# A change to a kernel

A Trainium2 kernel in Tile. Each change is traced through the code before it is run; then its result is given, and at the end why.

## The inputs

From the reference program:

~~~python
D_MODEL = 1024
BATCH = 1
SEQ = 256
DEPTH = 2
GRID_W = 64
CTX_LEN = 256
EPS = 1e-6
ROPE_BASE = 10000.0
A_HEADS = 8
A_KV_HEADS = 2
A_HEAD_DIM = 64
A_WINDOW = 128
A_BLOCK = 128
A_Q = A_HEADS * A_HEAD_DIM
A_KV = A_KV_HEADS * A_HEAD_DIM
A_OUT = A_Q
B_HEADS = 8
B_Q_RANK = 256
B_KV_RANK = 128
B_NOPE_DIM = 64
B_ROPE_DIM = 32
B_V_DIM = 64
B_QBLOCK = 128
B_OUT = B_HEADS * B_V_DIM
C_HEADS = 4
C_KEY_DIM = 64
C_VAL_DIM = 128
C_GATE_RANK = 16
C_GATE_TAU = 16.0
C_CHUNK = 64
C_QK = C_HEADS * C_KEY_DIM
C_V = C_HEADS * C_VAL_DIM
C_OUT = C_V
FFN_DIM = 2816
CONV_W = 3
IN_DIM = A_Q + 2 * A_KV + B_Q_RANK + B_KV_RANK + B_ROPE_DIM + 2 * C_QK + 2 * C_V + 2 * C_GATE_RANK + 3 * D_MODEL
kernel_name = 'hybrid_dit_gqa_mla_gla_convffn'
_drawn_inputs = setup_inputs
def setup_inputs(seed: int = 0) -> dict:
    key = jax.random.key(seed)
    ks = jax.random.split(key, 28)
    L, D = DEPTH, D_MODEL
    def nrm(k, shape, scale):
        return jax.random.normal(k, shape, jnp.float32) * scale
    def gain(k, shape):
        return 1.0 + 0.1 * jax.random.normal(k, shape, jnp.float32)
    return {
        'x': nrm(ks[0], (BATCH, SEQ, D), 1.0),
        'c': nrm(ks[1], (BATCH, D), 1.0),
        'ctx': nrm(ks[2], (BATCH, CTX_LEN, D), 1.0),
        'c_ctx': nrm(ks[3], (D,), 1.0),
        'w_mod': nrm(ks[4], (L, D, 6 * D), 0.5 * D ** -0.5),
        'b_mod': nrm(ks[5], (L, 6 * D), 0.02),
        'norm_mix': gain(ks[6], (L, D)),
        'norm_ffn': gain(ks[7], (L, D)),
        'w_in': nrm(ks[8], (L, D, IN_DIM), D ** -0.5),
        'a_sink': nrm(ks[9], (L, A_HEADS), 0.5),
        'b_q_norm': gain(ks[10], (L, B_Q_RANK)),
        'b_kv_norm': gain(ks[11], (L, B_KV_RANK)),
        'b_w_uq': nrm(ks[12], (L, B_Q_RANK, B_HEADS * (B_NOPE_DIM + B_ROPE_DIM)), B_Q_RANK ** -0.5),
        'b_w_ukv': nrm(ks[13], (L, B_KV_RANK, B_HEADS * (B_NOPE_DIM + B_V_DIM)), B_KV_RANK ** -0.5),
        'c_w_gate': nrm(ks[14], (L, 2, C_GATE_RANK, C_QK), C_GATE_RANK ** -0.5),
        'c_b_gate': nrm(ks[15], (L, 2, C_QK), 0.02),
        'c_head_norm': gain(ks[16], (L, C_V)),
        'w_br_a': nrm(ks[17], (L, A_OUT, D), A_OUT ** -0.5),
        'w_br_b': nrm(ks[18], (L, B_OUT, D), B_OUT ** -0.5),
        'w_br_c': nrm(ks[19], (L, C_OUT, D), C_OUT ** -0.5),
        'w_out': nrm(ks[20], (L, D, D), D ** -0.5),
        'w_up': nrm(ks[21], (L, D, 2 * FFN_DIM), D ** -0.5),
        'conv_w': nrm(ks[22], (L, CONV_W, 2 * FFN_DIM), CONV_W ** -0.5),
        'conv_b': nrm(ks[23], (L, 2 * FFN_DIM), 0.02),
        'w_down': nrm(ks[24], (L, FFN_DIM, D), FFN_DIM ** -0.5),
        'final_norm': gain(ks[25], (D,)),
    }
def setup_inputs(seed=0):
    import zlib
    import numpy as np
    out = dict(_drawn_inputs(seed))
    spreads = {}
    factors = {'a_sink': 8.0,
     'b_q_norm': 8.0,
     'b_kv_norm': 8.0,
     'c_b_gate': 8.0,
     'c_head_norm': 3.606,
     'conv_b': 6.784}
    for name, (base, spread) in spreads.items():
        noise = np.random.default_rng([zlib.crc32(name.encode()), seed]).standard_normal(out[name].shape)
        drawn = base * np.exp(spread * noise) if base else spread * noise
        out[name] = __import__('jax').numpy.asarray(drawn.astype(out[name].dtype))
    for name, factor in factors.items():
        out[name] = (out[name] * factor).astype(out[name].dtype)
    return out
~~~

## The kernel

This version passes the check below. Parts that the changes do not touch are left out, as marked.

~~~python
import numpy as np
from contextlib import ExitStack
import concourse.bass as bass
from concourse import mybir
F32 = mybir.dt.float32
F32R = mybir.dt.float32r
I32 = mybir.dt.int32
U32 = mybir.dt.uint32
AF = mybir.ActivationFunctionType
ALU = mybir.AluOpType
AX = mybir.AxisListType
PSUM = bass.MemoryType.PSUM
L = 2
D = 1024
KT = 8
T = 256
NTOK = 512
EPS = 1e-6
FT = 22
GROUPS = [(0, 8), (8, 16), (16, 22)]
PPL = 267
O_BMOD, O_NMIX, O_NFFN, O_BQN, O_BKVN, O_CHN, O_CONVW, O_CONVB, O_CBG, O_SINK, O_FIN = 0, 48, 56, 64, 66, 67, 71, 203, 247, 251, 259
LEVELS = [64, 32, 16, 8, 4, 2, 1]
T_CR, T_BQ, T_BKV, T_AK, T_AQ, T_AV, T_G = 0, 3, 5, 6, 7, 11, 12
C_ID, C_TB, C_PERM, C_SEL, C_END = 0, 128, 384, 512, 514
C_COSA, C_SINA = 0, 256
L_MA, L_LV, L_BM, L_END = 0, 256, 256 + 5 * 32, 257 + 5 * 32
def hybrid(nc, tc, I, out, dbg=None, stop=None):
# ... lines 29 to 31 left out
    V, S, G = nc.vector, nc.scalar, nc.gpsimd
    def dump(name, tile_ap):
        if name in dbg:
            nc.sync.dma_start(dbg[name], tile_ap)
    def pool(name, bufs=1):
        return tc.tile_pool(name=name, bufs=bufs, reuse_waits="tile")
    base = es.enter_context(pool("base"))
    small = es.enter_context(pool("small", 2))
    ps = es.enter_context(tc.tile_pool(name="ps", bufs=3, space=PSUM))
    def psum(tag, w=512):
        return ps.tile([128, 512], F32, tag=tag, name="ps_" + tag, bufs=2)[:, :w]
    alt = [0]
    def pair2(tag=None):
        alt[0] ^= tag is None
        return ps.tile([128, 2, 512], F32, tag=tag or "ts"[alt[0]], name="ps_pair", bufs=1)
    def one(w=512):
        return pair2()[:, 0, :w]
    def wtile(name):
        return small.tile([128, 512], F32, tag="w", name=name, bufs=4)
    cst = base.tile([128, C_END], F32, name="cst")
# ... lines 52 to 54 left out
    pp = base.tile([128, L * PPL], F32, name="pp")
    ones = base.tile([128, 128], F32, name="ones")
    MOD = [base.tile([128, 2, 48], F32, name=f"mod{l}") for l in range(L)]
    AB = [base.tile([128, 2, 2, 2, 8], F32, name=f"ab{l}") for l in range(L)]
    MODH = base.tile([128, 2, 2, 48], F32, name="modh")
    idr = base.tile([128, 128], F32R, name="idr")
    mar = base.tile([128, 2, 128], F32R, name="mar")
    nsink = base.tile([128, L, 8], F32, name="nsink")
    sil = base.tile([128, 2, D], F32, name="sil")
    def load_x():
        r = []
        for k in range(KT):
            t = base.tile([128, NTOK], F32, tag=f"x{k}", name="x")
            nc.sync.dma_start(t, I["xT"][k])
            r.append(t)
        return r
    x = []
    V.memset(ones, 1.0)
    def P(l, o, n=1):
        return pp[:, l * PPL + o:l * PPL + o + n]
    wmb = [8]
    def modcol(mp, l, t, both, tags=("wm", "jk")):
        wm = mp.tile([128, D], F32, tag=tags[0], name="wm", bufs={"wm": wmb[0], "q": 2}.get(tags[0], 1))
        nc.sync.dma_start(wm, I["wmod"][l, t])
        for s in range(2 if both else 1):
            jk = mp.tile([128, D], F32, tag=tags[1], name="jk", bufs=1)
            V.scalar_tensor_tensor(out=jk, in0=wm, scalar=1.0, in1=sil[:, s], op0=ALU.mult, op1=ALU.mult,
                                   accum_out=MOD[l][:, s, t:t + 1])
    def modhalf(mp, l, t):
        def step(i, s, hold):
            c = slice(512 * i, 512 * i + 512)
            if s == 0:
                hold["wm"] = mp.tile([128, 512], F32, tag="wm", name="wm", bufs=2)
                nc.sync.dma_start(hold["wm"], I["wmod"][l, t][:, c])
            wm = hold["wm"]
            jk = mp.tile([128, 512], F32, tag="jk", name="jk", bufs=1) if s == 0 else wm
            V.scalar_tensor_tensor(out=jk, in0=wm, scalar=1.0, in1=sil[:, s, c], op0=ALU.mult, op1=ALU.mult,
                                   accum_out=MODH[:, i, s, t:t + 1])
# ... lines 93 to 96 left out
        return r
    def modsum(l, wh, n=2, halves=False):
        c = slice(8 * wh, 8 * wh + 8)
        b = P(l, O_BMOD + 8 * wh, 8).unsqueeze(1).to_broadcast([128, n, 8])
        dst = MOD[l][:, 0:n, c]
        if halves:
            V.tensor_tensor(out=dst, in0=MODH[:, 0, :, c], in1=MODH[:, 1, :, c], op=ALU.add)
        V.tensor_tensor(out=dst, in0=dst, in1=b, op=ALU.add)
    def ab(l, sub, both=True):
        w = P(l, O_NMIX if sub == 0 else O_NFFN, 8)
        for s in range(2 if both else 1):
            V.scalar_tensor_tensor(out=AB[l][:, sub, s, 0], in0=MOD[l][:, s, 8 * (3 * sub + 1):8 * (3 * sub + 1) + 8],
                                   scalar=1.0, in1=w, op0=ALU.add, op1=ALU.mult)
            V.tensor_copy(AB[l][:, sub, s, 1], MOD[l][:, s, 24 * sub:24 * sub + 8])
    def mcol(l, which, s, j):
        return MOD[l][:, s, 8 * which + j:8 * which + j + 1]
    wn = [0]
    lo_mix = [1, 1, 0]
    def lo_on_pool(a, b, c=0):
        lo_mix[:] = [a, b, c]
    rings = [(es.enter_context(pool("ring")), 4)]
    def open_ring(st, name, n):
        rings.append((st.enter_context(pool(name)), n))
        st.callback(rings.pop)
    def load_w(ap, ncols):
        ring, n = next(r for i, r in enumerate(rings) if wn[0] % sum(c for _, c in rings) < sum(c for _, c in rings[:i + 1]))
        raw = ring.tile([128, 512], F32, tag="raw", name="raw", bufs=n)
        nc.sync.dma_start(raw[:, :ncols], ap)
        hi = ring.tile([128, 512], F32R, tag="whi", name="whi", bufs=n)
        lo = ring.tile([128, 512], F32R, tag="wlo", name="wlo", bufs=n)
        S.copy(hi[:, :ncols], raw[:, :ncols])
        wn[0] += 1
        e = G if lo_mix[2] % lo_mix[1] < lo_mix[0] else V
        lo_mix[2] += 1
        e.tensor_tensor(out=lo[:, :ncols], in0=raw[:, :ncols], in1=hi[:, :ncols].bitcast(F32), op=ALU.subtract)
        return hi, lo
    def mm3(o, ah, al, bh, bl, start, stop):
        mm(o, ah, bh, start=start, stop=False)
        mm(o, ah, bl, start=False, stop=False)
        mm(o, al, bh, start=False, stop=stop)
    def unit(ap, ah, al, w, nk=8, c0=0, p=None, pre=None):
        p = psum("mm", w) if p is None else p
        for k0 in range(0, nk, 4):
            n = min(4, nk - k0)
            hi, lo = pre.pop(0) if pre else load_w(ap[:, 128 * k0:128 * (k0 + n)], 128 * n)
            for kk in range(n):
                k = k0 + kk
                c = slice(kk * 128, kk * 128 + 128)
                mm3(p, hi[:, c], lo[:, c], ah[k][:, c0:c0 + w], al[k][:, c0:c0 + w], k == 0, k == nk - 1)
        return p
    def split(src, hi, lo, eng=None):
        S.copy(hi, src)
        (eng or V).tensor_tensor(out=lo, in0=src, in1=hi.bitcast(F32), op=ALU.subtract)
    def rsqrt(ss, n, inv_n):
        v = small.tile([128, 16], F32, tag="rv", name="rv")[:, :n]
        y = small.tile([128, 16], F32, tag="ry", name="ry")[:, :n]
        t = small.tile([128, 16], F32, tag="rt", name="rt")[:, :n]
# ... lines 154 to 179 left out
        parts = [acc, sq] if len(tiles) == KT else [acc]
        hold = {}
        def sums(hook=None):
            p = psum("o")
            hold["b"] = psum("o", w) if w > T else p[:, T:T + w]
            for a in parts:
                for i in range(nt):
                    mm(p[:, i:i + 1], a[:, i * 128:i * 128 + 128], ones[:, 0:1], start=a is acc and i == 0, stop=a is parts[-1] and i == nt - 1)
            if hook:
                hook()
            r, rk = rsqrt(p[:, :nt], nt, 1.0 / nfeat)
            hold["dg"] = dg = wtile("dg")
            for i in range(nt):
                V.tensor_scalar(out=dg[:, 128 * i:128 * i + 128], in0=ident, scalar1=r[:, i:i + 1], scalar2=rk * scale, op0=ALU.mult, op1=ALU.mult)
        def spread():
            mm(hold["b"], ones, hold["dg"][:, :w], start=True, stop=True)
            return hold["b"]
        return sums, spread
    def rms_bcast(tiles, w, nfeat, c0=0, hook=None):
        sums, spread = rms_steps(tiles, w, nfeat, c0)
        sums(hook)
        return spread()
    Hh = [None] * KT
    Hl = [None] * KT
    def hmod(l, sub, k, streams, rb, new=True):
        if streams[0] == 0 and new:
            Hh[k] = base.tile([128, 512], F32R, tag=f"hh{k}", name="hh")
            Hl[k] = base.tile([128, 512], F32R, tag=f"hl{k}", name="hl")
        tt = wtile("ht")
        for i, s in enumerate(streams):
# ... lines 210 to 215 left out
            V.scalar_tensor_tensor(out=Hl[k][:, c], in0=tt[:, r], scalar=b, in1=Hh[k][:, c].bitcast(F32),
                                   op0=ALU.add, op1=ALU.subtract)
    def norm(l, sub, s, new=True, keep=None):
        sums, spread = rms_steps(x, T, D, T * s)
        hold = []
        def second():
            rb = spread()
            if keep is not None:
                S.copy(keep, rb)
                rb = keep
            hold.append(rb)
        return [sums, second] + [lambda k=k: hmod(l, sub, k, [s], hold[0], new) for k in range(KT)]
    def run(steps, i, plan):
        for _ in range(plan.get(i, 0)):
            if steps:
                steps.pop(0)()
    UNITS = {0: 1, 2: 1, 3: 2, 4: 2, 5: 2, 6: 2}
    UP4 = {1: 1, 4: 1, 5: 3, 6: 3, 7: 2}
    FIRST = {0: 1, 2: 1, 3: 2, 4: 2, 5: 2, 6: 2}
    carried = []
    cbs = []
    def sil_load(mp, s):
        cb = mp.tile([128, D], F32, name=f"cb{s}")
        nc.sync.dma_start(cb, I["cb"][:, s])
        S.activation(sil[:, s], cb, AF.Tanh, scale=0.5)
        S.activation(cb, cb, AF.Copy, scale=0.5)
        cbs.append(cb)
    def constants():
        for s in range(2):
            V.scalar_tensor_tensor(out=sil[:, s], in0=sil[:, s], scalar=1.0, in1=cbs[s], op0=ALU.add, op1=ALU.mult)
        S.copy(idr, ident)
        mst = wtile("mst")
        nc.scalar.dma_start(mst[:, :256], I["lvl"][:, L_MA:L_MA + 256])
        S.copy(mar, mst[:, :256].rearrange("p (a b) -> p a b", a=2))
        for l in range(L):
            S.activation(nsink[:, l], P(l, O_SINK, 8), AF.Copy, scale=-1.0)
    def layer(l):
        last = l == L - 1
        lo_on_pool(0, 1)
        W = T if last else NTOK
        NS = W // T
        win = I["win"]
        st = ExitStack()
        def inunit(t, w, p=None, pre=None):
            return unit(win[l, t], Hh, Hl, w, p=p, pre=pre)
        def inload(t):
            return [load_w(win[l, t][:, 512 * i:512 * i + 512], 512) for i in range(2)]
# ... lines 263 to 266 left out
        NU = len(p7)
        with pool(f"mods{l}") as mp:
            if not last:
                cs = mp.tile([128, 2 * KT], F32, name="cs")
# ... lines 271 to 274 left out
                s32 = mp.tile([128, KT, 32], F32, name="s32")
                th = mp.tile([128, 2 * KT], F32, name="thm")
# ... lines 277 to 281 left out
                def mods_sum(k):
                    wm = mp.tile([128, KT, 256], F32, tag="wm0", name="wm0", bufs=4)
# ... lines 284 to 294 left out
                def mods_turn(k):
                    pc = pm[:, 256 * (k % 2):256 * (k % 2) + 4]
                    row = rows.pop(k)
                    for i in range(2):
                        mm(pc[:, 2 * i:2 * i + 2], row[:, 128 * i:128 * i + 128], sel, start=True, stop=True)
                    o = AB[0][:, 0, :, :, k]
                    S.activation(o[:, :, 0], pc[:, 2:4], AF.Identity, scale=P(0, O_NMIX + k), bias=c1[:, k:k + 1])
                    S.activation(o[:, :, 1], pc[:, 0:2], AF.Identity, bias=P(0, O_BMOD + k))
                rows = {}
                rb = rms_bcast(x, NTOK, D, hook=lambda: mods_sum(0))
                c1 = mp.tile([128, KT], F32, name="c1")
# ... lines 306 to 331 left out
        def slot(i, w, dt=F32, name="xs"):
            if last:
                return slots.tile([128, w], dt, tag=f"s{i}", name=name)
            return base.tile([128, NTOK], dt, tag=f"x{i}", name=name)
# ... lines 336 to 338 left out
        cqh = [yb_.tile([128, W], F32R, name=f"cqh{i}") for i in range(2)]
        cql = [yb_.tile([128, W], F32R, name=f"cql{i}") for i in range(2)]
        ckh = yb_.tile([128, NTOK], F32R, name="ckh")
        ckl = yb_.tile([128, NTOK], F32R, name="ckl")
        cgk = yb_.tile([96, NTOK], F32, name="cgk")
        av_ = yb_.tile([128, 4, 2, 2, 64], F32R, name="av")
        def k_tile(n):
            return yb_.tile([128, 2, NTOK], F32R, tag="kh", name="kh")[:n]
        def l_tile(n):
            return yb_.tile([128, 2, NTOK], F32R, tag="kl", name="kl")[:n]
        def q_tile(n):
            return yb_.tile([128, 2, W], F32R, tag="q", name="q", bufs=2)[:n]
        def ytiles(n):
            return ([yb_.tile([128, W], F32R, tag=f"yh{j}", name=n + "h") for j in range(4)],
                    [yb_.tile([128, W], F32R, tag=f"yl{j}", name=n + "l") for j in range(4)])
        with pool(f"c{l}") as cp:
            qk = [cp.tile([128, 2, NTOK], F32, name=f"qk{t}") for t in range(2)]
            lvm = cp.tile([128, L_END - L_LV], F32, name="lvm")
            smask = wtile("smask")
            wgr = wtile("wgr")
            wg = cp.tile([128, 512], F32R, name="wg")
            cg = cp.tile([128, NTOK], F32R, name="cg")
# ... lines 361 to 372 left out
            t1 = small.tile([128, 256], F32, tag="r1", name="t1", bufs=1)
# ... lines 374 to 380 left out
            scr = [cp.tile([128, W], F32, name=f"scr{j}") for j in range(4)]
            def silu(j, p):
                th = cp.tile([128, W], F32, tag="ths", name="ths", bufs=1)
                S.activation(th, p, AF.Tanh, scale=0.5)
                V.scalar_tensor_tensor(out=scr[j], in0=th, scalar=1.0, in1=p, op0=ALU.add, op1=ALU.mult)
            cv = [slot(tt, 512, name="cv") for tt in range(4)]
            vbanks = []
            def load_c(h, half):
                return [load_w(I["wcv"][l, h, i], 512) for i in (2 * half, 2 * half + 1)]
            def values_c(h, half, tag, ws):
                if half == 0:
                    vbanks[:] = [psum(tag), psum(tag)]
                for b, o in enumerate(vbanks):
                    for k in range(4 * half, 4 * half + 4):
                        wh, wl = (w[:, 256 * (k % 2):256 * (k % 2) + 256] for w in ws[k // 2 % 2])
                        for i in range(2):
                            c = slice(256 * b + 128 * i, 256 * b + 128 * i + 128)
                            mm3(o[:, 256 * i:256 * i + 256], Hh[k][:, c], Hl[k][:, c], wh, wl, k == 0 and i == 0, k == KT - 1 and i == 1)
                    if half:
                        for i in range(2):
                            (V.tensor_copy if h == 0 or i else S.copy)(cv[2 * b + i][:, 256 * h:256 * h + 256], o[:, 256 * i:256 * i + 256])
            def lowrank(t0, n, w, wcol, hi, lo, scale=1.0):
                raw = []
                def project(i, pre):
                    rw = cp.tile([128, NTOK], F32, tag=f"lr{i}", name="lr")[:, :w]
# ... lines 406 to 410 left out
                    def end():
                        rb = spread()
                        for i in range(n):
                            V.scalar_tensor_tensor(out=raw[i], in0=raw[i], scalar=P(l, wcol + i), in1=rb, op0=ALU.mult, op1=ALU.mult)
                            split(raw[i], hi[i], lo[i])
                    late.append(lambda: (sums(), late.append(end)))
                return [(lambda i=i: inload(t0 + i), lambda pre, i=i: project(i, pre)) for i in range(n)]
            def values_a(pre):
                rw = cp.tile([128, NTOK], F32, tag="lr1", name="avr")
                S.copy(rw, inunit(T_AV, NTOK, pre=pre))
                def turn():
                    vt = psum("o")
                    for tt in range(4):
                        nc.tensor.transpose(vt[:, 128 * tt:128 * tt + 128], rw[:, 128 * tt:128 * tt + 128], ident)
                    split(vt.rearrange("p (a h d) -> p a h d", a=4, h=2), av_[:, :, :, 0], av_[:, :, :, 1])
                late.append(turn)
            late = []
            def settle():
                now, late[:] = late[:], []
                for f in now:
                    f()
            ahead = []
            def other():
                now, late[:] = late[:], []
                load, go = others.pop(0)
                go(ahead.pop() if ahead else load())
                if others:
                    ahead.append(others[0][0]())
                for f in now:
                    f()
# ... lines 441 to 448 left out
            lab = [cp.tile([128, 2 * NTOK], F32, tag="ex", name="lab", bufs=3).rearrange("p (a b) -> p a b", a=2) for t in range(2)]
            mn = [cp.tile([128, 2, NTOK], F32, tag=f"atd{t}", name="mn") for t in range(2)]
            bbt = [cp.tile([128, 2 * NTOK], F32, name=f"bb{t}") for t in range(2)]
# ... lines 452 to 471 left out
            atd = [cp.tile([128, 2, nd, 128], F32, tag=f"atd{t}", name="atd") for t in range(2)]
            ato = [cp.tile([128, 2, nd, 128], F32, name=f"ato{t}") for t in range(2)]
            atc = [cp.tile([128, 2, nd, 32], F32, name=f"atc{t}") for t in range(2)]
            def pairs(aa, t, q, k, n, f):
                for b in range(nd):
                    for hh in range(2):
                        r = slice(64 * hh, 64 * hh + 64)
                        for g in range(0, 128, n):
                            c = 128 * b + g
                            mm(aa[g:g + n, hh, n * b:n * b + n], k[r, c:c + n], q[r, n * f(c // n):n * f(c // n) + n], start=True, stop=True)
            def own(t):
                aa = pair2()
                pairs(aa, t, qk[t][:, 0], qk[t][:, 1], 32, lambda i: i)
                S.activation(atc[t], aa[:, :, :32 * nd].rearrange("p h (a b) -> p h a b", b=32), AF.Copy, scale=2.0)
            def factors(li, s, t):
                ex = cp.tile([128, 2 * NTOK], F32, tag="ex", name="ex", bufs=3).rearrange("p (a b) -> p a b", a=2)[:, :, :W]
                nb = W // (2 * s)
                def at(ap, o, d, n, w=1):
                    return bass.AP(ap.tensor, ap.offset + o, [list(ap.ap[0]), [d, 2], [2 * s, nb], [w, n]])
                mid = at(bbt[t], s - 1, NTOK + 1, 2 * s if s > 1 else s, 0)
                q_out, k_out = at(ex[:, 0], s, -s, s), at(ex[:, 1], 0, s, s)
                if s == 128:
                    md = cp.tile([128, 2, 2, nb], F32, tag="md", name="md", bufs=2)
# ... lines 495 to 502 left out
                elif s > 1:
                    df = cp.tile([128, 2 * W], F32, tag="df", name="df", bufs=2)
# ... lines 505 to 553 left out
            def rope_raw(t, w, scale):
                raw = wtile("araw")
                S.activation(raw[:, :w], inunit(t, w), AF.Copy, scale=scale)
                return raw
            sst = cp.tile([128, 2, 2, 128], F32, name="sst")
            qs, kxs = [], []
            for t in range(2):
                kx = cp.tile([128, 2 * NTOK], F32, tag="ex", name="kx", bufs=3).rearrange("p (a b) -> p a b", a=2)[:, :, :T]
# ... lines 562 to 571 left out
            ssq = cp.tile([128, 16], F32, name="ssq")
            def out_local(i, hh):
                o = psum("o", 256).rearrange("p (a b) -> p a b", a=2)
                for t in range(2):
                    vh = slice(128 * (2 * t + hh), 128 * (2 * t + hh) + 128)
                    mm(o[:, t], atd[t][:, hh, i], cv[i][:, vh], start=t == 0, stop=False)
                    mm(o[:, t], ato[t][:, hh, i ^ 1], cv[i ^ 1][:, vh], start=False, stop=i >= 2 and t == 1)
                return o
            def out_state(i, hh, o):
                r = slice(64 * hh, 64 * hh + 64)
                for t in range(2):
                    for d in range(2):
                        mm(o[:, t], qs[t][r, d, 128 * i:128 * i + 128], sst[r, t, d], start=False, stop=t == 1 and d == 1)
            def out_end(i, hh, o):
                if i not in osb:
                    osb[i] = slot(4 + i, 512, name="osb").rearrange("p (a b) -> p a b", a=4)
                S.copy(osb[i][:, hh::2], o)
                for t in range(2):
                    sq = small.tile([128, 256], F32, tag="r1", name="osq", bufs=1)[:, :128]
                    V.scalar_tensor_tensor(out=sq, in0=o[:, t], scalar=1.0, in1=osb[i][:, 2 * t + hh], op0=ALU.mult, op1=ALU.mult,
                                           accum_out=ssq[:, 4 * i + 2 * t + hh:4 * i + 2 * t + hh + 1])
# ... lines 593 to 601 left out
            def local(n):
                i = 2 if not last else 0
                early.append(out_local(i, n))
                if not last:
                    out_end(i, n, early[n])
# ... lines 607 to 618 left out
            for t in range(2):
                q_ = cp.tile([128, 2 * NTOK], F32, tag="ex", name="qs", bufs=3).rearrange("p (a b) -> p a b", a=2)[:, :, :T]
# ... lines 621 to 641 left out
            R = [slice(0, 64), slice(64, 128)]
            def q_halves(raw, q2):
                for i in range(2):
                    a = raw[R[i], :W]
                    S.copy(q2[R[i], i], a)
                    V.tensor_tensor(out=q2[R[1 - i], i], in0=a, in1=q2[R[i], i].bitcast(F32), op=ALU.subtract)
            def rope(raw, bank="mm"):
                rp = psum(bank, T)
                mm(rp, perm, raw[:, :T], start=True, stop=True)
                t1 = small.tile([128, 256], F32, tag="r1", name="t1", bufs=1)
                V.tensor_tensor(out=t1, in0=rp, in1=sinA, op=ALU.mult)
                G.tensor_tensor(out=raw[:, :T], in0=raw[:, :T], in1=cosA, op=ALU.mult)
                V.tensor_tensor(out=raw[:, :T], in0=raw[:, :T], in1=t1, op=ALU.add)
            k2, kl, q2 = k_tile(128), l_tile(128)[:, 0], q_tile(128)
            rope(roped[0], "o")
            for i in range(2):
                for r in R:
                    S.copy(k2[r, i], roped[0][R[i]])
                V.tensor_tensor(out=kl[R[i]], in0=roped[0][R[i]], in1=k2[R[i], i].bitcast(F32), op=ALU.subtract)
            ych, ycl = ytiles("yc")
            for h in range(4):
                yt = one(W)
                for i in range(2 * NS):
                    nc.tensor.transpose(yt[:, 128 * i:128 * i + 128], osb[i][:, h], ident)
                yy = scr[h]
                V.scalar_tensor_tensor(out=yy, in0=yt, scalar=P(l, O_CHN + h), in1=yy, op0=ALU.mult, op1=ALU.mult)
                split(yy, ych[h], ycl[h], G if h % 4 < (1, 1)[l] else V)
                if h == 1:
                    rope(roped[1], "o")
                    q_halves(roped[1], q2)
        dump(f"yc{l}", ych[0].bitcast(F32))
        lo_on_pool(*((1, 1), (1, 2))[l])
        gp = st.enter_context(pool(f"g{l}"))
        m = [gp.tile([128, W], F32, name=f"m{j}") for j in range(KT)]
        steps_m = [f for t in range(16, 32) for f in modhalf(gp, l, t)] if not last else []
        ya_ = {}
        def yah(j):
            if j not in ya_:
                ya_[j] = slot(j, W, F32R, name="yah")[:, :W]
            return ya_[j]
        yal = [slot(4 + j, W, F32R, name="yal")[:, :W] for j in range(4)]
        def merge(br, yh, yl, j, first):
            gt = []
            def gate():
                gps = inunit(T_G + 8 * br + j, W)
                gt.append(m[j] if first else gp.tile([128, W], F32, tag="gt", name="gt", bufs=2))
                S.activation(gt[0], gps, AF.Tanh, scale=0.5)
            def product():
                p = unit(I["wbr"][l, br, j], yh, yl, W, nk=4)
                r = V.scalar_tensor_tensor(out=gt[0], in0=gt[0], scalar=1.0, in1=p, op0=ALU.add, op1=ALU.mult)
                if not first:
                    r = V.tensor_tensor(out=m[j], in0=m[j], in1=gt[0], op=ALU.add)
                return r.ins
            return [gate, product]
        def lead(steps, n):
            k = len(steps)
            return [f for i in range(-n, k) for f in ([steps[i + n][0]] if i + n < k else []) + ([steps[i][1]] if i >= 0 else [])]
        st2 = ExitStack()
        common = st2.enter_context(pool(f"att{l}"))
        def attn_run(first, prep, fills, masked, sinks):
            hd = {}
            tl = {}
            def scores(j, sidx, qt):
                qk_ = hd[j][0]
                w = 512 if sidx == 0 else 256
                kc = slice(0 if sidx == 0 else T, NTOK)
                qc = slice(T * sidx + 128 * qt, T * sidx + 128 * qt + 128)
                sp = pair2("s")
                mk = masked and sidx == 0
                n = len(qk_[0])
                for a, i in [(a, i) for a in range(n) for i in range(2)] if masked else [(a, i) for i in range(2) for a in range(n)]:
                    q, k = qk_[i][a]
                    mm(sp[:, i, :w], q[:, qc], k[:, kc], start=a == 0, stop=a == n - 1 and not mk)
                if mk:
                    for i in range(2):
                        mc = slice(128 * (1 - qt), 128 * (1 - qt) + 128)
                        mm(sp[:, i, mc], idr, mar[:, qt], start=False, stop=True)
                st_ = small.tile([128, 8], F32, tag="st", name="st_", bufs=4)
                ng = V.tensor_reduce(st_[:, 2:4], sp[:, :, :w], axis=AX.X, op=ALU.max, negate=True)
                if sinks:
                    ng = V.tensor_tensor(out=st_[:, 2:4], in0=st_[:, 2:4], in1=nsink[:, l, j::4], op=ALU.min)
                    V.tensor_tensor(out=st_[:, 0:2], in0=st_[:, 2:4], in1=nsink[:, l, j::4], op=ALU.subtract)
                if steps_m:
                    with tc.issue_after(ng.ins):
                        for _ in range(2):
                            steps_m.pop(0)()
                pts = [common.tile([128, 512], F32, tag="p", name="p", bufs=(4, 6)[l])[:, :w] for _ in range(2)]
                for i in range(2):
                    S.activation(pts[i], sp[:, i, :w], AF.Exp, bias=st_[:, 2 + i:3 + i], accum_out=st_[:, 4 + i:5 + i])
                if sinks:
                    S.activation(st_[:, 0:2], st_[:, 0:2], AF.Exp)
                    V.tensor_tensor(out=st_[:, 4:6], in0=st_[:, 4:6], in1=st_[:, 0:2], op=ALU.add)
                V.reciprocal(st_[:, 6:8], st_[:, 4:6])
                for i in range(2):
                    (G if i < (0, 1)[l] else V).tensor_scalar(out=pts[1 - i], in0=pts[1 - i], scalar1=st_[:, 7 - i:8 - i], scalar2=None, op0=ALU.mult)
                tl[j, sidx, qt] = pts
            def values(j, sidx, qt):
                nk = 4 if sidx == 0 else 2
                pts = tl.pop((j, sidx, qt))
                if qt == 0:
                    for g in "hl":
                        tl[g] = [common.tile([128, 4, T], F32R, tag="pt" + g, name="pt" + g, bufs=2)[:, :nk] for _ in range(2)]
                    if sidx == 0:
                        tl["o"] = [psum("o") for _ in range(2)]
                pth, ptl = tl["h"], tl["l"]
                tp = pair2("t")
                for i in range(2):
                    for b in range(nk):
                        c = slice(128 * b, 128 * b + 128)
                        nc.tensor.transpose(tp[:, i, c], pts[i][:, c], ident)
                for i in range(2):
                    tv = tp[:, i, :128 * nk].rearrange("p (a b) -> p a b", b=128)
                    dh, dl = pth[i][:, :, 128 * qt:128 * qt + 128], ptl[i][:, :, 128 * qt:128 * qt + 128]
                    S.copy(dh, tv)
                    V.tensor_tensor(out=dl, in0=tv, in1=dh.bitcast(F32), op=ALU.subtract)
                return None if qt == 0 else lambda: outputs(j, sidx)
            def outputs(j, sidx):
                _, v, y_ = hd[j]
                nk = 4 if sidx == 0 else 2
                pth, ptl, op = tl["h"], tl["l"], tl["o"]
                cc = slice(T * sidx, T * sidx + T)
                for i in range(2):
                    for b in range(nk):
                        vb = 4 - nk + b
                        full = lambda: mm(op[i][:, cc], v[:, vb, i].rearrange("p a d -> p (a d)"), pth[i][:, b], start=b == 0, stop=b == nk - 1)
                        if b == 0:
                            full()
                        mm(op[i][0:64, cc], v[:, vb, i, 0], ptl[i][:, b], start=False, stop=False)
                        if b > 0:
                            full()
                if sidx == NS - 1:
                    y = common.tile([128, W], F32, tag="y", name="y", bufs=1)
                    for i in range(2):
                        r = slice(64 * i, 64 * i + 64)
                        S.copy(y[r], op[i][64:128, :W])
                        V.tensor_tensor(out=y[r], in0=op[i][0:64, :W], in1=y[r], op=ALU.add)
                    split(y, *y_(), G if (0, 0)[l] else V)
            steps = [(j, s, q) for j in range(4) for s in range(NS) for q in range(2)]
            hd[0] = first
            parts = []
            def step_on():
                if parts:
                    parts.pop(0)()
            per = 2 // NS
            nfill = [per] * (len(steps) + 1)
            nfill[len(steps) // 2] -= 1
            if per == 2:
                nfill[0] -= 1
            fills = list(fills)
            for i, stp in enumerate(steps + [None]):
                if stp is not None:
                    scores(*stp)
                    if stp[1:] == (0, 0):
                        parts, ready = prep(stp[0] + 1)
                    step_on()
                    if stp[1:] == (NS - 1, 1):
                        while parts:
                            step_on()
                        if ready:
                            hd[stp[0] + 1] = ready()
                pv = values(*steps[i - 1]) if i else None
                for n in range(nfill[i]):
                    fills.pop(0)()
                    if n == 0 and pv:
                        pv()
                        pv = None
                    if last:
                        step_on()
                if pv:
                    pv()
            return hd.get(4)
        kb, yb = [], []
        def prep_b(pr):
            if pr == 4:
                return [], None
            vb = common.tile([128, 4, 2, 2, 64], F32R, tag="vb", name="vb", bufs=2)
            kf, qfs, kv = [], [], []
            def keys():
                kv.extend(load_w(I["wukv"][l, pr], 256))
                kp = psum("mm")
                mm3(kp, kv[0][:, :128], kv[1][:, :128], ckh, ckl, True, True)
                for i in range(2):
                    kf.append(wtile("kf")[0:64])
                    S.copy(kf[i], kp[64 * i:64 * i + 64])
            def queries(hh):
                uqh, uql = load_w(I["wuq"][l, pr][:, 256 * hh:256 * hh + 256], 256)
                qp = psum("mm", W)
                for k in range(2):
                    c = slice(128 * k, 128 * k + 128)
                    mm3(qp, uqh[:, c], uql[:, c], cqh[k], cql[k], k == 0, k == 1)
                qf = wtile("qf")[:96, :W]
                S.copy(qf[0:64], qp[0:64])
                t1 = small.tile([128, 256], F32, tag="r1", name="t1", bufs=1)
                V.tensor_tensor(out=t1[64:96], in0=qp[64:96, :T], in1=tabB[64:96], op=ALU.mult)
                V.tensor_tensor(out=qf[64:96, :T], in0=qp[96:128, :T], in1=tabB[96:128], op=ALU.mult)
                V.tensor_tensor(out=qf[64:96, :T], in0=qf[64:96, :T], in1=t1[64:96], op=ALU.add)
                if NS == 2:
                    S.copy(qf[64:96, T:], qp[64:96, T:])
                qfs.append(qf)
            def vals():
                p = psum("mm")
                for tt in range(4):
                    c = slice(128 * tt, 128 * tt + 128)
                    mm3(p[:, c], ckh[:, c], ckl[:, c], kv[0][:, 128:256], kv[1][:, 128:256], True, True)
                split(p.rearrange("p (a h d) -> p a h d", a=4, h=2), vb[:, :, :, 0], vb[:, :, :, 1])
            def ready():
                if pr == 0:
                    kb.extend([k_tile(96), l_tile(96)])
                    for i in range(2):
                        split(cgk[64:96], kb[0][64:96, i], kb[1][64:96, i])
                qq = []
                for i in range(2):
                    split(kf[i], kb[0][0:64, i], kb[1][0:64, i])
                    qb = q_tile(96)
                    qh, ql = qb[:, 0], qb[:, 1]
                    split(qfs[i], qh, ql)
                    qq.append([(qh, kb[0][:, i]), (qh, kb[1][:, i]), (ql, kb[0][:, i])])
                return qq, vb, lambda: (yb[0][pr], yb[1][pr])
            return [keys, vals, lambda: queries(0), lambda: queries(1)], ready
        def prep_a(j):
            if j == 4:
                return prep_b(0)
            q, qt = [], [] if j else [q2]
            parts = [] if j == 0 else [lambda: q.append(rope_raw(T_AQ + j, W, 0.125)), lambda: rope(q[0])]
            def ready():
                if j:
                    qt.append(q_tile(128))
                    q_halves(q[0], qt[0])
                return [[(qt[0][:, i], k2[:, i]), (qt[0][R[i], i], kl[R[i]])] for i in range(2)], av_, lambda: (yah(j), yal[j])
            return parts, ready
        fills = lead([merge(2, ych, ycl, j, True) for j in range(KT)], (0, 2)[l])
        first = attn_run(prep_a(0)[1](), prep_a, fills, True, True)
        dump(f"ya{l}", yah(0).bitcast(F32))
        yb.extend(ytiles("yb"))
        attn_run(first, prep_b, lead([merge(0, [yah(i) for i in range(4)], yal, j, False) for j in range(KT)], (0, 0)[l]), False, False)
        dump(f"yb{l}", yb[0][0].bitcast(F32))
        st2.close()
        lo_on_pool(*((0, 1), (1, 2))[l])
        mo = st.enter_context(pool(f"mo{l}"))
        mh, ml = [], []
        for j in range(KT):
            r = [f() for f in merge(1, *yb, j, False)][1]
            mh.append(mo.tile([128, W], F32R, name=f"mh{j}"))
            ml.append(mo.tile([128, W], F32R, name=f"ml{j}"))
            S.activation(mh[j], m[j], AF.Copy, scale=0.5)
            r = V.scalar_tensor_tensor(out=ml[j], in0=m[j], scalar=0.5, in1=mh[j].bitcast(F32), op0=ALU.mult, op1=ALU.subtract).ins
            if not last:
                with tc.issue_after(r):
                    modcol(yb_, 0, 32 + j, True, ("q", "kl"))
        if not last:
            modsum(l, 2, halves=True)
            modsum(l, 3, halves=True)
            modsum(l, 4)
            ab(l, 1)
        dump(f"m{l}", m[0])
        if not last:
            x[:] = load_x()
        lo_on_pool(0, 1)
        hsteps = []
        if last:
            for k in range(KT):
                Hh[k] = base.tile([128, NTOK], F32R, tag=f"hh{k}", name="xeh")
                Hl[k] = base.tile([128, NTOK], F32R, tag=f"hl{k}", name="xel")
                split(AB[l][:, 1, 0, 1, k:k + 1].to_broadcast([128, 2]), Hh[k][:, T - 2:T], Hl[k][:, T - 2:T])
        for s in range(NS):
            c = slice(T * s, T * s + T)
            for j in range(KT):
                p = unit(I["wout"][l, j], mh, ml, T, c0=T * s)
                V.scalar_tensor_tensor(out=x[j][:, c], in0=p, scalar=mcol(l, 2, s, j), in1=x[j][:, c], op0=ALU.mult, op1=ALU.add)
                run(hsteps, j, UNITS)
                if last:
                    a = AB[l][:, 1, 0, 0, j:j + 1]
                    S.activation(Hh[j][:, T:NTOK], x[j][:, :T], AF.Copy, scale=a)
                    V.scalar_tensor_tensor(out=Hl[j][:, T:NTOK], in0=x[j][:, :T], scalar=a, in1=Hh[j][:, T:NTOK].bitcast(F32),
                                           op0=ALU.mult, op1=ALU.subtract)
            while hsteps:
                hsteps.pop(0)()
            rb = x[0][:, T:]
            hsteps = norm(l, 1, s, False, rb) if last else norm(l, 1, s)
        st.close()
        dump(f"xm{l}", x[0])
        with pool(f"f{l}") as fp, ExitStack() as rst:
            nf = (3, 2)[l]
            ps_s, ps_t = pair2("s"), pair2("t")
            p4 = [ps_s[:, 0], ps_s[:, 1], ps_t[:, 0], ps_t[:, 1]]
            for s in range(NS):
                q = slice(T * s, T * s + T)
                for k in range(KT):
# ... lines 930 to 943 left out
            def bank(w):
                turn[0] += 1
                t = ("mmst", "mmoo")[l][turn[0] % 4]
                return psum("mm", w) if t == "m" else psum("o", w) if t == "o" else pair2(t)[:, 0, :w]
            def up(i):
                if i >= 4:
                    return unit(I["wup"][l, i], Hh, Hl, W, p=bank(W))
                if not last:
                    return p4[i]
                u = fp.tile([128, T], F32, tag="ue", name="ue", bufs=2)
                cu = small.tile([128, 1], F32, tag="cu", name="cu")
                V.tensor_copy(cu, p4[i][:, 0:1])
                V.tensor_tensor(out=u, in0=p4[i][:, 2:T + 2], in1=rb, op=ALU.mult)
                S.activation(u, u, AF.Identity, bias=cu)
                return u
            def conv(p, t):
                y = fp.tile([128, NTOK], F32, tag="cy", name="cy", bufs=4)[:, :W]
                w = [P(l, O_CONVW + 44 * i + t) for i in range(3)]
                S.activation(y, p, AF.Identity, bias=P(l, O_CONVB + t), scale=w[1])
                pv = p.rearrange("p (s t) -> p s t", t=T)
                yv = y.rearrange("p (s t) -> p s t", t=T)
                V.scalar_tensor_tensor(out=yv[:, :, 1:], in0=pv[:, :, :T - 1], scalar=w[0], in1=yv[:, :, 1:], op0=ALU.mult, op1=ALU.add)
                V.scalar_tensor_tensor(out=yv[:, :, :T - 1], in0=pv[:, :, 1:], scalar=w[2], in1=yv[:, :, :T - 1], op0=ALU.mult, op1=ALU.add)
                return y
            mtodo = {}
            if not last:
                def later(key, l, tiles, both=True):
                    mtodo.setdefault(key, []).extend([lambda t=t: modcol(fp, l, t, both) for t in tiles])
                for i in range(4):
# ... lines 973 to 983 left out
            def todo(key, ins):
                with tc.issue_after(ins):
                    for g in mtodo.pop(key, []):
                        g()
            def inner(f):
                g = conv(up(2 * f), f)
                v = conv(up(2 * f + 1), FT + f)
                th = fp.tile([128, NTOK], F32, tag="th", name="th", bufs=2)[:, :W]
# ... lines 992 to 994 left out
                hi = fp.tile([128, W], F32R, tag="ach", name="ach", bufs=nac)
                lo = fp.tile([128, W], F32R, tag="acl", name="acl", bufs=nac)
# ... lines 997 to 1027 left out
    xo = es.enter_context(pool("xo")).tile([128, KT, T], F32, name="xo")
# ... lines 1029 to 1050 left out
    def ang(rot):
        n = rot // 4
        inv = np.power(np.float32(10000.0), -np.arange(n, dtype=np.float32) / np.float32(n)).astype(np.float32)
        return np.concatenate([row[:, None] * inv, col[:, None] * inv], 1).astype(np.float32)
# ... lines 1055 to 1072 left out
def _tiles(w, cols):
    K = w.shape[0]
    n = len(cols) // 128
    return w[:, cols].reshape(K // 128, 128, n, 128).transpose(2, 1, 0, 3).reshape(n, 128, K)
# ... lines 1077 to 1087 left out
    win, win7, wcv, wbr, wout, wup, wup4, wdn, wuq, wukv, wmod = ([] for _ in range(11))
    o = np.cumsum([0, 512, 128, 128, 256, 128, 32, 256, 256, 512, 512, 32, 3072])
    aq, ak, av, bq, bkv, bkr, cq, ck, cv, cr, cg, gt = [np.arange(o[n], o[n + 1]) for n in range(12)]
    for l in range(L):
        b = l * PPL
        def put(off, a):
            pp[:, b + off:b + off + a.shape[0]] = a.T
# ... lines 1095 to 1109 left out
        first = np.concatenate([misc, ck, cq, cr[:256]])
# ... lines 1111 to 1139 left out
def kernel(**inputs):
# ... lines 1141 to 1145 left out
    aps = {k: nc.dram_tensor(k, a.shape, mybir.dt.from_np(a.dtype), kind="ExternalInput").ap() for k, a in arrays.items()}
    out = nc.dram_tensor("out", (KT, 128, T), F32, kind="ExternalOutput").ap()
# ... lines 1148 to 1153 left out
~~~

## The check

Each version is built for the chip and then run in the instruction-level simulator with its race detector on. The run must end, and the outputs must be finite and agree with the reference within bounds. A version can fail by a data race, a semaphore race, a deadlock, NaN or inf, wrong values, a read of memory that it has not written, or a refusal by the build. The simulator fills memory that was never written with NaN and refuses most reads of bytes that still belong to an earlier tile. Tile gives a tile its slot at its first write; tiles of one tag take their slots in the order in which the code first writes them, while other ready work may be reordered; a deadlock over slots is found when the kernel is built.

## Change 1, to the kernel above

~~~diff
--- before.py
+++ after.py
@@ -680,14 +680,14 @@
                 ya_[j] = slot(j, W, F32R, name="yah")[:, :W]
             return ya_[j]
         yal = [slot(4 + j, W, F32R, name="yal")[:, :W] for j in range(4)]
-        def merge(br, yh, yl, j, first):
+        def merge(br, ys, j, first):
             gt = []
             def gate():
                 gps = inunit(T_G + 8 * br + j, W)
-                gt.append(m[j] if first else gp.tile([128, W], F32, tag="gt", name="gt", bufs=2))
+                gt.append(m[j] if first else gp.tile([128, W], F32, tag="gt", name="gt", bufs=3))
                 S.activation(gt[0], gps, AF.Tanh, scale=0.5)
             def product():
-                p = unit(I["wbr"][l, br, j], yh, yl, W, nk=4)
+                p = unit(I["wbr"][l, br, j], *ys(), W, nk=4)
                 r = V.scalar_tensor_tensor(out=gt[0], in0=gt[0], scalar=1.0, in1=p, op0=ALU.add, op1=ALU.mult)
                 if not first:
                     r = V.tensor_tensor(out=m[j], in0=m[j], in1=gt[0], op=ALU.add)
@@ -698,11 +698,12 @@
             return [f for i in range(-n, k) for f in ([steps[i + n][0]] if i + n < k else []) + ([steps[i][1]] if i >= 0 else [])]
         st2 = ExitStack()
         common = st2.enter_context(pool(f"att{l}"))
-        def attn_run(first, prep, fills, masked, sinks):
+        def attn_runs(first, prep, fills, nfill):
             hd = {}
             tl = {}
             def scores(j, sidx, qt):
                 qk_ = hd[j][0]
+                masked = sinks = j < 4
                 w = 512 if sidx == 0 else 256
                 kc = slice(0 if sidx == 0 else T, NTOK)
                 qc = slice(T * sidx + 128 * qt, T * sidx + 128 * qt + 128)
@@ -721,7 +722,7 @@
                 if sinks:
                     ng = V.tensor_tensor(out=st_[:, 2:4], in0=st_[:, 2:4], in1=nsink[:, l, j::4], op=ALU.min)
                     V.tensor_tensor(out=st_[:, 0:2], in0=st_[:, 2:4], in1=nsink[:, l, j::4], op=ALU.subtract)
-                if steps_m:
+                if steps_m and (j, sidx, qt) != (0, 0, 0):
                     with tc.issue_after(ng.ins):
                         for _ in range(2):
                             steps_m.pop(0)()
@@ -776,23 +777,18 @@
                         S.copy(y[r], op[i][64:128, :W])
                         V.tensor_tensor(out=y[r], in0=op[i][0:64, :W], in1=y[r], op=ALU.add)
                     split(y, *y_(), G if (0, 0)[l] else V)
-            steps = [(j, s, q) for j in range(4) for s in range(NS) for q in range(2)]
+            steps = [(j, s, q) for j in range(8) for s in range(NS) for q in range(2)]
             hd[0] = first
             parts = []
             def step_on():
                 if parts:
                     parts.pop(0)()
-            per = 2 // NS
-            nfill = [per] * (len(steps) + 1)
-            nfill[len(steps) // 2] -= 1
-            if per == 2:
-                nfill[0] -= 1
             fills = list(fills)
             for i, stp in enumerate(steps + [None]):
                 if stp is not None:
                     scores(*stp)
                     if stp[1:] == (0, 0):
-                        parts, ready = prep(stp[0] + 1)
+                        parts, ready = prep(stp[0] + 1) if stp[0] < 7 else ([], None)
                     step_on()
                     if stp[1:] == (NS - 1, 1):
                         while parts:
@@ -809,11 +805,9 @@
                         step_on()
                 if pv:
                     pv()
-            return hd.get(4)
+            assert not fills
         kb, yb = [], []
         def prep_b(pr):
-            if pr == 4:
-                return [], None
             vb = common.tile([128, 4, 2, 2, 64], F32R, tag="vb", name="vb", bufs=2)
             kf, qfs, kv = [], [], []
             def keys():
@@ -844,6 +838,10 @@
                     c = slice(128 * tt, 128 * tt + 128)
                     mm3(p[:, c], ckh[:, c], ckl[:, c], kv[0][:, 128:256], kv[1][:, 128:256], True, True)
                 split(p.rearrange("p (a h d) -> p a h d", a=4, h=2), vb[:, :, :, 0], vb[:, :, :, 1])
+            def out():
+                if not yb:
+                    yb.extend(ytiles("yb"))
+                return yb[0][pr], yb[1][pr]
             def ready():
                 if pr == 0:
                     kb.extend([k_tile(96), l_tile(96)])
@@ -856,11 +854,11 @@
                     qh, ql = qb[:, 0], qb[:, 1]
                     split(qfs[i], qh, ql)
                     qq.append([(qh, kb[0][:, i]), (qh, kb[1][:, i]), (ql, kb[0][:, i])])
-                return qq, vb, lambda: (yb[0][pr], yb[1][pr])
+                return qq, vb, out
             return [keys, vals, lambda: queries(0), lambda: queries(1)], ready
         def prep_a(j):
-            if j == 4:
-                return prep_b(0)
+            if j >= 4:
+                return prep_b(j - 4)
             q, qt = [], [] if j else [q2]
             parts = [] if j == 0 else [lambda: q.append(rope_raw(T_AQ + j, W, 0.125)), lambda: rope(q[0])]
             def ready():
@@ -869,18 +867,27 @@
                     q_halves(q[0], qt[0])
                 return [[(qt[0][:, i], k2[:, i]), (qt[0][R[i], i], kl[R[i]])] for i in range(2)], av_, lambda: (yah(j), yal[j])
             return parts, ready
-        fills = lead([merge(2, ych, ycl, j, True) for j in range(KT)], (0, 2)[l])
-        first = attn_run(prep_a(0)[1](), prep_a, fills, True, True)
-        dump(f"ya{l}", yah(0).bitcast(F32))
-        yb.extend(ytiles("yb"))
-        attn_run(first, prep_b, lead([merge(0, [yah(i) for i in range(4)], yal, j, False) for j in range(KT)], (0, 0)[l]), False, False)
+        fills = lead([merge(2, lambda: (ych, ycl), j, True) for j in range(KT)], (0, 2)[l])
+        fills += lead([merge(0, lambda: ([yah(i) for i in range(4)], yal), j, False) for j in range(KT)], 0)
+        third = [merge(1, lambda: yb, j, False) for j in range(KT)]
+        ng = 3
+        fills += [g for g, _ in third[:ng]]
+        nslot = 8 * NS * 2 + 1
+        nfill = [2 // NS] * nslot
+        nfill[0] = 2
+        nfill[-1] += 1
+        attn_runs(prep_a(0)[1](), prep_a, fills, nfill)
+        while steps_m:
+            steps_m.pop(0)()
         dump(f"yb{l}", yb[0][0].bitcast(F32))
         st2.close()
         lo_on_pool(*((0, 1), (1, 2))[l])
         mo = st.enter_context(pool(f"mo{l}"))
         mh, ml = [], []
         for j in range(KT):
-            r = [f() for f in merge(1, *yb, j, False)][1]
+            r = third[j][1]()
+            if j + ng < KT:
+                third[j + ng][0]()
             mh.append(mo.tile([128, W], F32R, name=f"mh{j}"))
             ml.append(mo.tile([128, W], F32R, name=f"ml{j}"))
             S.activation(mh[j], m[j], AF.Copy, scale=0.5)
~~~

### Trace

1. Hunks in order.
- `merge`: takes a thunk `ys`, called inside `product`; tag `gt` in pool `gp` goes from `bufs=2` to `bufs=3`.
- `attn_run` becomes `attn_runs`, with `nfill` passed in; `masked = sinks = j < 4` touches `mar`, `idr`, `nsink`.
- `steps_m` pops are skipped at (0,0,0); touches `MODH` and tags `wm`, `jk` of `gp`.
- `steps` runs j over 8; the local `nfill` goes; `prep` is skipped at j=7; `assert not fills` added.
- `prep_b`: the `pr == 4` exit goes; `out()` creates the `yb` tiles (tags `yh0..3`, `yl0..3`) on first use.
- `prep_a`: j ≥ 4 maps to `prep_b(j - 4)`.
- Driver: one fill list (branch 2, branch 0, three gates of branch 1); `steps_m` drained; the `mo` loop runs product j, then gate j+3.

2. Do the fill counts match? `lead` gives 16 entries per branch, so 16+16+3 = 35. l=0: NS=2, nslot=33, base 1, `nfill[0] = 2`, last slot 2: 2+31+2 = 35. l=1: NS=1, nslot=17, base 2, `nfill[0] = 2`, last slot 3: 16·2+3 = 35. `steps + [None]` has 33 and 17 entries. No pop from an empty list, and the assert holds.

3. l=0: is `yah(3)` written before the first branch-0 product? Slot 0 pops fills 0,1; slot i (1..31) pops fill i+1; slot 32 pops 33,34. With lead 0 the order is g0,p0,...: branch 2 fills 0..15, its p7 at slot 14. Branch 0 g0 is fill 16 (slot 15), p0 is fill 17 (slot 16). Steps index as 4j+2s+q, so (3,1,1) is step 15. At slot 16: `pv = values(*steps[15])` returns `outputs(3,1)`; the loop runs `fills.pop(0)()` and only then `if n == 0 and pv: pv()`. So fill 17, branch-0 p0, is traced before `outputs(3,1)`. That call holds `if sidx == NS - 1: ... split(y, *y_(), ...)`, the only write of `yah(3)` and `yal[3]`.

4. Following it. In p0, `ys()` evaluates `[yah(i) for i in range(4)]`; `ya_` holds 0..2, written at slots 4, 8, 12, and `yah(3)` is created here through `slot(3, W, F32R)`, base tag `x3`. `unit(..., nk=4)` at k=3 issues `mm3(p, hi, lo, ah[3], al[3], ...)`, reading `yah(3)` and `yal[3]` (tag `x7`), neither with a prior write. The tag's bytes last held `cv[3]` and `osb[3]`. A tile receives its slot at its first write, and dependencies follow trace order, so the later `split` is ordered after this read, not before it. In the passing version branch 0 fills began only in the second run, after the `None` slot had run `pv()` for (3,1,1); merging the runs removed that slot. The read of unwritten tiles in layer 0 happens on every schedule.

5. l=1, same question. Slot i pops 2i and 2i+1 (slot 16 pops 32..34). Steps index as 2j+q; (3,0,1) is step 7, its `pv` runs at slot 8 after fill 16 (branch 0 g0) and before fill 17 (p0). Here `yah(3)` is written first by `outputs(3,0)`, so layer 1 is ordered correctly by the `n == 0` line. The fault belongs to layer 0 only, where one fill per slot puts the product first.

6. Do `yb` tiles overwrite `ych`/`ycl` early? They share tags `yh{j}`, `yl{j}` with one slot each. l=0: `outputs(4,1)` follows step 19 at slot 20; the last reader, branch 2 p7, is at slot 14. l=1: `lead(…, 2)` ends with p7 as fill 15, slot 7; `outputs(4,0)` is at slot 10. Both writes come after the last reads. `yb` is complete after the last `pv()`, and `third[j][1]` runs only in the `mo` loop, where `*ys()` expands a filled list of two.

7. Tag `gt`, three slots, l=0. Branch 0 g7 is fill 30 (slot 29), p7 fill 31 (slot 30), releasing its tile. Third gates are fills 32 (slot 31), 33, 34 (slot 32): three live tiles. In the `mo` loop product j reads and frees gt_j (`m[j] = m[j] + gt[0]`) before gate j+3 is traced; j=0 frees one, g3 takes it; j=4 issues g7; j=5..7 issue none. l=1: p7 is fill 31 at slot 15, gates 32..34 at slot 16. At most three live, so no slot cycle arises from this tag.

8. Order of `m[j]`: branch 2 with `first=True` writes `m[j]` in fills 0..15; branch 0 adds in 17..31; branch 1 adds in the `mo` loop before `mh[j]` is formed. The summation order is unchanged.

9. `steps_m`, l=0. The list builder in `modhalf` is left out. `step(i, s, hold)` has i in 0..1 and s in 0..1, which suggests 4 steps × 16 = 64; 31 score calls pop 62 in pairs, and `while steps_m` drains the rest before `modsum(l, 2, halves=True)`. Tags `wm`, `jk` belong to `gp`, still open after the drain. An even length keeps the pair pop from underflowing.

10. Masks and sinks: `nsink[:, l, j::4]` is read only for j<4, giving two columns each. For j≥4 `masked` is false, the ordering is `(a, i) for i ... for a`, as in the former second run. `prep` at j=3 gives `prep_b(0)`, at j=6 `prep_b(3)`, at j=7 `([], None)`; `hd[7]` is set at step (6, NS−1, 1).

11. Handover from A to B. `ready()` for pr=0 writes `kb` over tags `kh`, `kl` at step (3, NS−1, 1), after the last `scores` that reads `k2`, `kl`; this position is the same as before. `scores(4,0,0)` now precedes `values` of j=3's last step: tag `p` then holds two pairs, 4 tiles, within `bufs=(4, 6)[l]`. `tl["o"]` for j=4 is renewed at slot 17 (l=0), after `outputs(3,1)` at slot 16. `pair2("s")` is free once the Exp activations have read it.

12. Space: one more `gt` slot is W·4 = 2048 bytes per partition for l=0, 1024 for l=1. The pools' full contents are partly left out, so the total cannot be formed; an overflow at build is possible but not shown.

13. Weighing. The certain fault is step 4: in layer 0, branch-0 product 0 reads `yah(3)` and `yal[3]` before `outputs(3,1)` writes them. It is expected to appear as a read of never-written tiles or of bytes still owned by `cv[3]`/`osb[3]`. A build refusal, for space or for a read of a tile with no slot, could come earlier but rests on nothing printed. The forecast is a failure by an unwritten read.

Verdict before the run: it reads memory that it has not written, or goes out of bounds (chance of passing: 4 in 100).

### Result

The version read memory that it had not written, or went out of bounds.

~~~text
RuntimeError: Attempt to read data for sbuf tensor yah_3776 (id: 608) accessed memory that's potentially conflicting with
  - rot_2208 (line 335, 
~~~

## Trying a fix

Step 4 found this fault: yah_3776 is layer 0's yah(3), read before outputs(3,1) writes it. The conflicting rot_2208 comes from line 335, the base.tile return of slot; the list is cut after it. Starting with one fill puts p0 at slot 17.

~~~diff
--- before.py
+++ after.py
@@ -875,6 +875,5 @@
         nslot = 8 * NS * 2 + 1
         nfill = [2 // NS] * nslot
-        nfill[0] = 2
-        nfill[-1] += 1
+        nfill[-1] += NS
         attn_runs(prep_a(0)[1](), prep_a, fills, nfill)
         while steps_m:
~~~

Layer 0 now pops fill i at slot i: g0 at slot 16, then outputs(3,1), then p0 at slot 17. Totals stay 32+3 and 32+3, so the assert holds; layer 1 is unchanged. Slot 32 takes three gates, within the three gt slots, after p7 at slot 31. Layer 0's branch 2 ends at slot 15, before yb at slot 20. A slot deadlock or hidden later fault remains possible. Chance of passing: 85 in 100.

The patched version passed the check.

The pass confirms the order: in layer 0 `p0` now follows `outputs(3,1)`, and no slot deadlock or later fault appeared (the patched version was not run on a chip). The patch cures the fault. It gives up the second fill at slot 0 in layer 0, so most later fills there sit one slot later. Running `pv()` ahead of the fills at slot 16 would also put the write before the read, but that was not run.

## Why change 1 failed

A consumer has to stand after its producer in the code, because Tile derives dependencies from that order; the simulator's refusal of an earlier tile's bytes only reports the breach. Before the change, the first run's last `pv()` ended ahead of the second run's fills. A chip would be harmed too (not run): stale bytes would enter the matmul and be added into `m[0]`.

The trace in hindsight. Steps 3 and 4 decided it, and their counts hold on recount. Step 5 blames "one fill per slot" for layer 0, which is only half the reason: the patched layer 0 still pops one fill at slot 16, and that fill is `g0`. It was the second fill at slot 0 that moved `p0` to slot 16.

One detail is not borne out by the message. Step 4 says "The tag's bytes last held `cv[3]` and `osb[3]`", and step 13 repeats both names. As far as it is printed, the message names a `rot` tile, which is made through `slot` in left-out lines. By the printed lines `osb[3]` takes tag `x7`, the tag of `yal[3]`.

The runs settle the doubts of steps 12 and 13: the build found space for the third `gt` slot, and the early read was met as a read of another tile's bytes. Step 9's count of 64 was a guess on left-out lines; the patched version shows that no pop underflows. The trace named no second fault, and the runs showed none.

To carry over. When two interleaved loops are merged into one and a filler list is redistributed over the slots, find the slot and the position within it of each filler's first read. Confirm that the deferred call writing its inputs is traced earlier, separately for each layer's fills-per-slot count.
